# Regrouping the down projection's 128-row blocks into more Winograd pairs (six to eight), with the tile placement and stop flags adjusted

A Trainium2 kernel in Tile, reviewed for correctness before it was run.

## The reference

~~~python
import math
import jax, jax.numpy as jnp
from jax import lax
import numpy as np
D_MODEL = 1024
BATCH = 1
SEQ = 256
DEPTH = 1
HEAD_DIM = 64
A_HEADS = 6
IDX_HEADS = 8
IDX_DIM = 64
A_TOPK_MAX = 256
A_Q_BLOCK = 128
B_SLOTS = 4
B_PATTERNS = ((128, 1), (512, 4), (2048, 16))
B_GROUPS = 3
B_PAD = 2048
B_Q_BLOCK = 64
C_HEADS = 6
C_BLOCK = 256
C_TOPK = 3
C_Q_CHUNK = 32
N_BUCKETS = 32
MAX_DISTANCE = 2048
N_BIAS_HEADS = A_HEADS + B_GROUPS * B_SLOTS + C_HEADS
D_FF = 4 * D_MODEL
PLE_DIM = 256
N_BRANCH = 3
ALPHA = (2 * DEPTH) ** 0.25
BETA = (8 * DEPTH) ** -0.25
LN_EPS = 1e-5
NEG = -1e30
IN_WIDTHS = (
    A_HEADS * HEAD_DIM, HEAD_DIM, HEAD_DIM,
    IDX_HEADS * IDX_DIM, IDX_DIM, IDX_HEADS,
    B_GROUPS * B_SLOTS * HEAD_DIM, B_SLOTS * HEAD_DIM, B_SLOTS * HEAD_DIM,
    C_HEADS * HEAD_DIM, C_HEADS * HEAD_DIM, C_HEADS * HEAD_DIM,
)
D_IN = sum(IN_WIDTHS)
SPLIT_POINTS = tuple(int(c) for c in np.cumsum(IN_WIDTHS)[:-1])
kernel_name = "hybrid_dsa_dilated_moba_deepnorm"
def layer_norm(x, g, b):
    xf = x.astype(jnp.float32)
    mu = jnp.mean(xf, axis=-1, keepdims=True)
    var = jnp.mean(jnp.square(xf - mu), axis=-1, keepdims=True)
    return ((xf - mu) * lax.rsqrt(var + LN_EPS) * g + b).astype(x.dtype)
def rel_bucket(dist):
    n = jnp.maximum(dist, 0)
    max_exact = N_BUCKETS // 2
    nf = jnp.maximum(n, 1).astype(jnp.float32)
    large = max_exact + (jnp.log(nf / max_exact) / math.log(MAX_DISTANCE / max_exact)
                         * (N_BUCKETS - max_exact)).astype(jnp.int32)
    large = jnp.minimum(large, N_BUCKETS - 1)
    return jnp.where(n < max_exact, n, large)
def masked_softmax(logits, mask):
    return jax.nn.softmax(jnp.where(mask, logits.astype(jnp.float32), NEG), axis=-1)
def dsa_mixer(q, k, v, iq, ik, iw, bias_tab):
    bsz, s_len = q.shape[0], q.shape[1]
    topk = min(A_TOPK_MAX, s_len // 4)
    scale = HEAD_DIM ** -0.5
    iscale = IDX_DIM ** -0.5
    kpos = jnp.arange(s_len)
    qloc = jnp.arange(A_Q_BLOCK)
    def block(t0):
        qb = lax.dynamic_slice_in_dim(q, t0, A_Q_BLOCK, axis=1)
        iqb = lax.dynamic_slice_in_dim(iq, t0, A_Q_BLOCK, axis=1)
        iwb = lax.dynamic_slice_in_dim(iw, t0, A_Q_BLOCK, axis=1)
        tpos = t0 + qloc
        sc = jnp.einsum('bqhd,bsd->bqhs', iqb, ik) * iscale
        index = jnp.einsum('bqh,bqhs->bqs', iwb, jax.nn.relu(sc)).astype(jnp.float32)
        causal = kpos[None, :] <= tpos[:, None]
        index = jnp.where(causal[None], index, -jnp.inf)
        _, sel = lax.top_k(index, topk)
        ksel = jax.vmap(lambda kb, ib: kb[ib])(k, sel)
        vsel = jax.vmap(lambda vb, ib: vb[ib])(v, sel)
        dist = tpos[None, :, None] - sel
        bias = jnp.moveaxis(bias_tab[rel_bucket(dist)], -1, 2)
        logits = jnp.einsum('bqhd,bqkd->bqhk', qb, ksel).astype(jnp.float32) * scale + bias
        probs = masked_softmax(logits, (dist >= 0)[:, :, None, :])
        return jnp.einsum('bqhk,bqkd->bqhd', probs.astype(v.dtype), vsel)
    starts = jnp.arange(s_len // A_Q_BLOCK) * A_Q_BLOCK
    out = lax.map(block, starts)
    return jnp.moveaxis(out, 0, 1).reshape(bsz, s_len, A_HEADS * HEAD_DIM)
def dilated_mixer(q, k, v, bias_tab):
    bsz, s_len = q.shape[0], q.shape[1]
    scale = HEAD_DIM ** -0.5
    kp = jnp.pad(k, ((0, 0), (B_PAD, 0), (0, 0), (0, 0)))
    vp = jnp.pad(v, ((0, 0), (B_PAD, 0), (0, 0), (0, 0)))
    qloc = jnp.arange(B_Q_BLOCK)
    def block(t0):
        qb = lax.dynamic_slice_in_dim(q, t0, B_Q_BLOCK, axis=1)
        tpos = t0 + qloc
        maxes, denoms, outs = [], [], []
        for g, (win, dil) in enumerate(B_PATTERNS):
            offs = jnp.arange(win // dil + 1) * dil
            kc = lax.dynamic_slice_in_dim(kp, t0 + B_PAD - win, B_Q_BLOCK + win, axis=1)
            vc = lax.dynamic_slice_in_dim(vp, t0 + B_PAD - win, B_Q_BLOCK + win, axis=1)
            lidx = qloc[:, None] + win - offs[None, :]
            kg = kc[:, lidx]
            vg = vc[:, lidx]
            bias = bias_tab[rel_bucket(offs), g * B_SLOTS:(g + 1) * B_SLOTS].T
            logits = jnp.einsum('bqhd,bqjhd->bqhj', qb[:, :, g], kg).astype(jnp.float32) * scale + bias
            valid = (tpos[:, None] - offs[None, :]) >= 0
            logits = jnp.where(valid[None, :, None, :], logits, NEG)
            m = jnp.max(logits, axis=-1, keepdims=True)
            e = jnp.exp(logits - m)
            den = jnp.sum(e, axis=-1, keepdims=True)
            outs.append(jnp.einsum('bqhj,bqjhd->bqhd', (e / den).astype(v.dtype), vg))
            maxes.append(m)
            denoms.append(den)
        m_all = jnp.stack(maxes)
        wts = jnp.stack(denoms) * jnp.exp(m_all - jnp.max(m_all, axis=0, keepdims=True))
        wts = wts / jnp.sum(wts, axis=0, keepdims=True)
        return jnp.sum(wts.astype(v.dtype) * jnp.stack(outs), axis=0)
    starts = jnp.arange(s_len // B_Q_BLOCK) * B_Q_BLOCK
    out = lax.map(block, starts)
    return jnp.moveaxis(out, 0, 1).reshape(bsz, s_len, B_SLOTS * HEAD_DIM)
def moba_mixer(q, k, v, bias_tab):
    bsz, s_len, n_h, dh = q.shape
    scale = dh ** -0.5
    nblk = -(-s_len // C_BLOCK)
    pad = nblk * C_BLOCK - s_len
    kp = jnp.pad(k, ((0, 0), (0, pad), (0, 0), (0, 0)))
    vp = jnp.pad(v, ((0, 0), (0, pad), (0, 0), (0, 0)))
    kb = kp.reshape(bsz, nblk, C_BLOCK, n_h, dh)
    k_mean = jnp.mean(kb, axis=2)
    kbh = jnp.moveaxis(kb, 3, 1)
    vbh = jnp.moveaxis(vp.reshape(bsz, nblk, C_BLOCK, n_h, dh), 3, 1)
    ntop = min(C_TOPK, nblk)
    bi = jnp.arange(bsz)[:, None, None, None]
    hi = jnp.arange(n_h)[None, None, :, None]
    tab_h = bias_tab.T
    kin = jnp.arange(C_BLOCK)
    qloc = jnp.arange(C_Q_CHUNK)
    def chunk(t0):
        qc = lax.dynamic_slice_in_dim(q, t0, C_Q_CHUNK, axis=1)
        tpos = t0 + qloc
        cur = t0 // C_BLOCK
        gate = jnp.einsum('bqhd,bnhd->bqhn', qc, k_mean).astype(jnp.float32)
        gate = jnp.where(jnp.arange(nblk) < cur, gate, -jnp.inf)
        _, sel = lax.top_k(gate, ntop)
        ksel = kbh[bi, hi, sel]
        vsel = vbh[bi, hi, sel]
        dist_sel = tpos[None, :, None, None, None] - (sel[..., None] * C_BLOCK + kin)
        bias_sel = tab_h[hi[..., None], rel_bucket(dist_sel)]
        l_sel = jnp.einsum('bqhd,bqhnkd->bqhnk', qc, ksel).astype(jnp.float32) * scale + bias_sel
        valid_sel = jnp.broadcast_to((sel < cur)[..., None], l_sel.shape)
        kown = lax.dynamic_slice_in_dim(kp, cur * C_BLOCK, C_BLOCK, axis=1)
        vown = lax.dynamic_slice_in_dim(vp, cur * C_BLOCK, C_BLOCK, axis=1)
        dist_own = tpos[:, None] - (cur * C_BLOCK + kin)[None, :]
        bias_own = jnp.moveaxis(bias_tab[rel_bucket(dist_own)], -1, 1)[None]
        l_own = jnp.einsum('bqhd,bkhd->bqhk', qc, kown).astype(jnp.float32) * scale + bias_own
        valid_own = jnp.broadcast_to((dist_own >= 0)[None, :, None, :], l_own.shape)
        n_sel = ntop * C_BLOCK
        logits = jnp.concatenate([l_sel.reshape(bsz, C_Q_CHUNK, n_h, n_sel), l_own], axis=-1)
        mask = jnp.concatenate([valid_sel.reshape(bsz, C_Q_CHUNK, n_h, n_sel), valid_own], axis=-1)
        probs = masked_softmax(logits, mask).astype(v.dtype)
        p_sel = probs[..., :n_sel].reshape(bsz, C_Q_CHUNK, n_h, ntop, C_BLOCK)
        p_own = probs[..., n_sel:]
        return (jnp.einsum('bqhnk,bqhnkd->bqhd', p_sel, vsel)
                + jnp.einsum('bqhk,bkhd->bqhd', p_own, vown))
    starts = jnp.arange(s_len // C_Q_CHUNK) * C_Q_CHUNK
    out = lax.map(chunk, starts)
    return jnp.moveaxis(out, 0, 1).reshape(bsz, s_len, n_h * dh)
def setup_inputs(seed: int = 0) -> dict:
    key = jax.random.key(seed)
    ks = jax.random.split(key, 20)
    def nrm(k, shape, fan_in, gain=1.0):
        return jax.random.normal(k, shape, jnp.float32) * (gain * fan_in ** -0.5)
    def small(k, shape, s=0.02):
        return jax.random.normal(k, shape, jnp.float32) * s
    a_w = A_HEADS * HEAD_DIM
    b_w = B_SLOTS * HEAD_DIM
    c_w = C_HEADS * HEAD_DIM
    return {
        "x": jax.random.normal(ks[0], (BATCH, SEQ, D_MODEL), jnp.float32),
        "p": jax.random.normal(ks[1], (DEPTH, BATCH, SEQ, PLE_DIM), jnp.float32),
        "w_in": nrm(ks[2], (DEPTH, D_MODEL, D_IN), D_MODEL),
        "w_gate": nrm(ks[3], (DEPTH, D_MODEL, N_BRANCH * D_MODEL), D_MODEL),
        "w_br_a": nrm(ks[4], (DEPTH, a_w, D_MODEL), a_w, BETA),
        "w_br_b": nrm(ks[5], (DEPTH, b_w, D_MODEL), b_w, BETA),
        "w_br_c": nrm(ks[6], (DEPTH, c_w, D_MODEL), c_w, BETA),
        "w_out": nrm(ks[7], (DEPTH, D_MODEL, D_MODEL), D_MODEL, BETA),
        "ln1_g": 1.0 + small(ks[8], (DEPTH, D_MODEL)),
        "ln1_b": small(ks[9], (DEPTH, D_MODEL)),
        "w_up": nrm(ks[10], (DEPTH, D_MODEL, D_FF), D_MODEL, BETA),
        "w_down": nrm(ks[11], (DEPTH, D_FF, D_MODEL), D_FF, BETA),
        "w_ple_gate": nrm(ks[12], (DEPTH, D_MODEL, D_MODEL), D_MODEL),
        "w_ple": nrm(ks[13], (DEPTH, PLE_DIM, D_MODEL), PLE_DIM, BETA),
        "ln2_g": 1.0 + small(ks[14], (DEPTH, D_MODEL)),
        "ln2_b": small(ks[15], (DEPTH, D_MODEL)),
        "rel_bias": small(ks[16], (N_BUCKETS, N_BIAS_HEADS), 0.1),
    }
def reference(x, p, w_in, w_gate, w_br_a, w_br_b, w_br_c, w_out, ln1_g, ln1_b,
              w_up, w_down, w_ple_gate, w_ple, ln2_g, ln2_b, rel_bias):
    bsz, s_len, _ = x.shape
    bias_a = rel_bias[:, :A_HEADS]
    bias_b = rel_bias[:, A_HEADS:A_HEADS + B_GROUPS * B_SLOTS]
    bias_c = rel_bias[:, A_HEADS + B_GROUPS * B_SLOTS:]
    for i in range(DEPTH):
        proj = x @ w_in[i]
        aq, ak, av, iq, ik, iw, bq, bk, bv, cq, ck, cv = jnp.split(proj, SPLIT_POINTS, axis=-1)
        o_a = dsa_mixer(aq.reshape(bsz, s_len, A_HEADS, HEAD_DIM), ak, av,
                        iq.reshape(bsz, s_len, IDX_HEADS, IDX_DIM), ik, iw, bias_a)
        o_b = dilated_mixer(bq.reshape(bsz, s_len, B_GROUPS, B_SLOTS, HEAD_DIM),
                            bk.reshape(bsz, s_len, B_SLOTS, HEAD_DIM),
                            bv.reshape(bsz, s_len, B_SLOTS, HEAD_DIM), bias_b)
        o_c = moba_mixer(cq.reshape(bsz, s_len, C_HEADS, HEAD_DIM),
                         ck.reshape(bsz, s_len, C_HEADS, HEAD_DIM),
                         cv.reshape(bsz, s_len, C_HEADS, HEAD_DIM), bias_c)
        gates = jax.nn.sigmoid(x @ w_gate[i]).reshape(bsz, s_len, N_BRANCH, D_MODEL)
        merged = (gates[:, :, 0] * (o_a @ w_br_a[i])
                  + gates[:, :, 1] * (o_b @ w_br_b[i])
                  + gates[:, :, 2] * (o_c @ w_br_c[i]))
        x = layer_norm(ALPHA * x + merged @ w_out[i], ln1_g[i], ln1_b[i])
        h = jnp.square(jax.nn.relu(x @ w_up[i])) @ w_down[i]
        ple = jax.nn.sigmoid(x @ w_ple_gate[i]) * (p[i] @ w_ple[i])
        x = layer_norm(ALPHA * x + h + ple, ln2_g[i], ln2_b[i])
    return x
_drawn_inputs = setup_inputs
def setup_inputs(seed=0):
    import zlib
    import numpy as np
    out = dict(_drawn_inputs(seed))
    spreads = {}
    factors = {'ln1_g': 23.368,
     'ln1_b': 22.182,
     'ln2_g': 23.767,
     'ln2_b': 23.732,
     'rel_bias': 8.0,
     'p': 3.133,
     'w_ple_gate': 4.668,
     'w_ple': 3.118}
    for name, (base, spread) in spreads.items():
        noise = np.random.default_rng([zlib.crc32(name.encode()), seed]).standard_normal(out[name].shape)
        drawn = base * np.exp(spread * noise) if base else spread * noise
        out[name] = __import__('jax').numpy.asarray(drawn.astype(out[name].dtype))
    for name, factor in factors.items():
        out[name] = (out[name] * factor).astype(out[name].dtype)
    return out
~~~

## The kernel before

This version passed the check below.

~~~python
import math
from contextlib import ExitStack
import numpy as np
import concourse.bass as bass
import concourse.tile as tile
from concourse import mybir
from concourse._compat import with_exitstack
from concourse.masks import make_identity
F32 = mybir.dt.float32
F32R = mybir.dt.float32r
ALU = mybir.AluOpType
AF = mybir.ActivationFunctionType
AX = mybir.AxisListType
PSUM = bass.MemoryType.PSUM
DRAM = bass.MemoryType.DRAM
D = 1024
S = 256
KT = D // 128
DH = 64
N_BUCKETS = 32
MAX_DISTANCE = 2048
N_BIAS = 24
TOPK = 64
ALPHA = 2.0 ** 0.25
EPS = 1e-5
NEG = -1e30
GONE = -3e38
N_U = 384
COPIES = 23
AQ, AK, AV, IQ, IK, IW, BQ, BK, BV, CQ, CK, CV = (
    0, 384, 448, 512, 1024, 1088, 1096, 1864, 2120, 2376, 2760, 3144)
AHEAD = 4
FIRST = 4
DV = 640
TASKS = ("4 va 5 g 6 7 g 8 g g 9 g 10 11 g 12 g g vb g 13 14 g g 15 16 g g 17 18 g g "
         "19 g c 20 g c g c 21 g c g c g c g g g c c a a a a o o o o").split()
class Weights:
    def __init__(self, tc, raw, part):
        self.tc, self.nc = tc, tc.nc
        self.raw, self.part = raw, part
        self.units, self.done, self.parts, self.after = [], 0, {}, ()
        self.subs, self.copies, self.loads = [], [], []
    def add(self, src, n, hi=None, lo=None, stage=None, by="v", urgent=0, at=(0, 0)):
        i = len(self.units)
        self.units.append((src, n, hi, lo, stage, by, urgent, at))
        return i
    def _split(self, u):
        nc = self.nc
        src, n, hi, lo, r, by, _, at = self.units[u]
        if callable(src):
            r = src()
        elif r is None:
            r = self.raw.tile([128, 1024], F32, name="raw", tag="raw")[:, :n]
        if not callable(src):
            self.loads.append(nc.sync.dma_start(r, src).ins)
        if hi is None:
            hi = self.part.tile([128, 1152], F32R, name="whi", tag="whi")[:, at[0]:at[0] + n]
            lo = self.part.tile([128, 1152], F32R, name="wlo", tag="wlo")[:, at[1]:at[1] + n]
        self.copies.append(nc.scalar.copy(hi, r).ins)
        cut = ((nc.vector, slice(None)),) if by == "v" else (
            (nc.vector, slice(0, by * n // 1024)), (nc.gpsimd, slice(by * n // 1024, n)))
        for e, c in cut:
            i = e.tensor_tensor(lo[:, c], r[:, c], hi[:, c].bitcast(F32), op=ALU.subtract)
        self.subs.append(i.ins)
        self.parts[u] = (hi, lo)
    def get(self, i, ahead=AHEAD):
        while self.done <= min(i + ahead, len(self.units) - 1):
            with ExitStack() as held:
                held.enter_context(self.tc.high_priority(offset=self.units[self.done][6]))
                ins = self.after
                if self.units[self.done][2] is not None:
                    ins = (*ins, self.copies[-1], self.subs[-1])
                for x in ins:
                    held.enter_context(self.tc.issue_after(x))
                self._split(self.done)
            self.done += 1
        return self.parts.pop(i)
@with_exitstack
def hybrid_layer(ctx: ExitStack, tc: tile.TileContext, x0, xn, pT, wqk, wva, wvb, wg, wbc, wba,
                 wout, wup, wdn, wpg, wple, lnrow, rel, onehot, pick, out):
    nc = tc.nc
    pe, act, dve, pool = nc.tensor, nc.scalar, nc.vector, nc.gpsimd
    keep = ctx.enter_context(tc.tile_pool(name="keep", bufs=1))
    raw = ctx.enter_context(tc.tile_pool(name="raw", bufs=5))
    part = ctx.enter_context(tc.tile_pool(name="part", bufs=5))
    queries = ctx.enter_context(ExitStack())
    qpool = queries.enter_context(tc.tile_pool(name="q", bufs=8))
    dram = ctx.enter_context(tc.tile_pool(name="dr", bufs=1, space=DRAM))
    mm = ctx.enter_context(tc.tile_pool(name="mm", bufs=3, space=PSUM))
    banks = ctx.enter_context(tc.tile_pool(name="banks", bufs=1, space=PSUM))
    W = Weights(tc, raw, part)
    def turns(ids):
        while True:
            for i in ids:
                yield banks.tile([128, 512], F32, name=f"b{i}", tag=f"b{i}")
    ps_s, ps_t, ps_v, ps_a = turns((0, 1, 2)), turns((3,)), turns((4,)), turns((0, 1, 3, 2, 4))
    ident = keep.tile([128, 128], F32, name="ident")
    make_identity(nc, ident)
    half = keep.tile([128, 1], F32, name="half")
    warm = keep.tile([128, 1], F32, name="warm")
    ph = keep.tile([128, 2, S], F32R, name="ph")
    pl = keep.tile([128, 2, S], F32R, name="pl")
    pool.memset(half, -0.5)
    with tc.high_priority(offset=1000):
        act.activation(warm, half, AF.Exp)
    t = banks.tile([128, 512], F32, name="b4", tag="b4")
    for _ in range(13):
        pe.transpose(t[:, 0:128], ident, ident)
    pin = tc.keep_in_program_order
    def prod(ps, a, b, first, last, hold=False, more=False):
        i = pe.matmul(ps, lhsT=a[0], rhs=b[0], start=first, stop=False, skip_group_check=more)
        if hold:
            pin(i)
        pe.matmul(ps, lhsT=a[0], rhs=b[1], start=False, stop=False, skip_group_check=more)
        pe.matmul(ps, lhsT=a[1], rhs=b[0], start=False, stop=last, skip_group_check=more)
    def gemm(ps, units, xs, k=0):
        for u in units:
            hi, lo = W.get(u)
            for o in range(0, hi.shape[1], 128):
                prod(ps, (hi[:, o:o + 128], lo[:, o:o + 128]), xs[k], k == 0, k == len(xs) - 1)
                k += 1
    mid = ctx.enter_context(ExitStack())
    pm = mid.enter_context(tc.tile_pool(name="pm", bufs=1))
    one = ctx.enter_context(ExitStack())
    right = lambda n, b: one.enter_context(tc.tile_pool(name=n, bufs=b, side="right"))
    p1, k1, kp = (right(n, b) for n, b in (("p1", 1), ("k1", 2), ("kp", 3)))
    xh = p1.tile([128, KT, S], F32R, name="xh")
    xl = p1.tile([128, KT, S], F32R, name="xl")
    xs = [(xh[:, k], xl[:, k]) for k in range(KT)]
    n_u = [0]
    def add(*a, at=(0, 0)):
        i = n_u[0]
        n_u[0] += 1
        return W.add(*a, by=DV if i < 58 else "v", at=at)
    G = pm.tile([128, 24, S], F32, name="G")
    u_q = [[] for _ in range(FIRST)]
    u_g, u_bc, u_ba, u_out = [], [], [], []
    for t in TASKS:
        if t == "va":
            u_va = [add(wva[i], 656) for i in range(4)]
        elif t == "vb":
            u_vb = [add(wvb[i], 768) for i in range(4)]
        elif t in "gcao":
            u, w, n = {"g": (u_g, wg, 1024), "c": (u_bc, wbc, 640), "a": (u_ba, wba, 768),
                       "o": (u_out, wout, 1024)}[t]
            u.append([add(w[len(u)], n, at=(8, 8) if t in "ca" else (0, 0))])
        else:
            u_q.append([add(wqk[int(t) - FIRST], 1024)])
    def toeplitz(h0, step):
        t = tp.tile([128, 3, 256], F32, name="T", tag="T")
        for i in range(3):
            nc.sync.dma_start(t[:, i], bass.AP(
                tensor=tabd.tensor,
                offset=tabd.offset + (h0 + i * step) * COPIES * N_U + 127,
                ap=[[N_U - 16, 8], [N_U - 1, 16], [1, 256]]))
        return t
    pts = [p1.tile([128, 2, 384], F32R, name=f"pt{i}") for i in range(2)]
    idx = p1.tile([128, 384], F32, name="idx")
    am = p1.tile([128, 384], F32, name="am")
    pool.memset(idx, 0.0)
    pool.affine_select(idx[:, 0:128], idx[:, 0:128], pattern=[[-1, 128]], compare_op=ALU.is_ge,
                       fill=NEG, base=0, channel_multiplier=1)
    pool.affine_select(idx[:, 128:384], idx[:, 128:384], pattern=[[-1, 256]],
                       compare_op=ALU.is_ge, fill=NEG, base=128, channel_multiplier=1)
    QC = (slice(0, 128), slice(128, 384))
    def mmbank(shape):
        t = mm.tile([128, 512], F32, name="mm", tag="mm")
        return t[:, 0:256] if shape == 256 else t
    last = [None]
    banks_first = [False]
    def freed(*ins):
        if banks_first[0]:
            W.after = tuple(i.ins for i in ins)
        return ins[0].ins
    def q_pair(ps, scale=-0.125):
        q = qpool.tile([128, 2, S], F32R, name="q", tag="q")
        last[0] = freed(
            act.mul(q[:, 0], ps, scale),
            dve.scalar_tensor_tensor(q[:, 1], ps, scale, q[:, 0].bitcast(F32), op0=ALU.mult,
                                     op1=ALU.subtract))
        return q
    def k_pair(a, b=None):
        k = (kp if b is None else k1).tile([128, 2, S], F32R, name="k", tag="k")
        for d, ps in ((slice(0, 128), a),) if b is None else ((slice(0, 64), a),
                                                             (slice(64, 128), b)):
            freed(act.copy(k[d, 0], ps),
                  dve.tensor_tensor(k[d, 1], ps, k[d, 0].bitcast(F32), op=ALU.subtract))
        return k
    n_g, n_c = [0], [0]
    def fill(what):
        for w in what:
            if w == "g":
                ps = mmbank(256)
                gemm(ps, u_g[n_g[0]], xs)
                freed(act.activation(G[:, n_g[0]], ps, AF.Tanh, scale=0.5))
                n_g[0] += 1
                continue
            f = n_c[0]
            n_c[0] += 1
            hi, lo = W.get(u_bc[f][0])
            ps = mmbank(512).rearrange("p (i s) -> p i s", i=2)
            for i, (k0, k1) in enumerate(((3, 5), (5, 8))):
                for k in range(k0, k1):
                    c = slice((k - 3) * 128, (k - 2) * 128)
                    prod(ps[:, i], (hi[:, c], lo[:, c]), (op[:, k, 0], op[:, k, 1]), k == k0,
                         k == k1 - 1)
            g = G[:, 3 * f + 1:3 * f + 3]
            freed(dve.scalar_tensor_tensor(g, g, 1.0, ps, op0=ALU.add, op1=ALU.mult))
            dve.tensor_tensor(g[:, 0], g[:, 0], g[:, 1], op=ALU.add)
    def feat(f):
        ps = mmbank(256)
        gemm(ps, u_q[f], xs)
        if f > 4:
            next(side, None)
        return ps
    def logits(k, *qs):
        ss = [next(ps_s if n < 3 else ps_t)[:, 0:384] for n in range(2 * len(qs))]
        with tc.high_priority(offset=500):
            for b in range(2):
                c = slice(b * 128, (b + 1) * 128)
                for n, q in enumerate(qs):
                    for i, (x, y) in enumerate(((1, 0), (0, 0), (0, 1))):
                        for h in (1, 0):
                            d = slice(64 * h, 64 * h + 64)
                            m = pe.matmul(ss[2 * n + h][:, QC[b]], lhsT=q[d, x, c],
                                          rhs=k[d, y, 0:128 * (b + 1)], start=i == 0, stop=i == 2)
                            if b or n or i or not h:
                                tc.keep_in_program_order(m)
        return ss
    V = p1.tile([128, 2, 11, 128], F32R, name="V")
    iw = p1.tile([128, 2, 8], F32, name="iw")
    op = pm.tile([128, 8, 2, S], F32R, name="op")
    def values(units, n, h0, heads, withiw):
        pss = [mmbank(512) for _ in range(2)]
        for i in range(4):
            hi, lo = W.get(units[i])
            for j in range(2):
                k = 2 * i + j
                c = slice(j * n, (j + 1) * n)
                for b in range(2):
                    t = slice(b * 128, (b + 1) * 128)
                    prod(pss[b][:, :n], (xh[:, k, t], xl[:, k, t]), (hi[:, c], lo[:, c]),
                         k == 0, k == KT - 1)
        v_out(pss, n, h0, heads, withiw)
    def v_out(pss, n, h0, heads, withiw):
        for b in range(2):
            src = pss[b][:, :heads * DH].rearrange("p (h d) -> p h d", d=DH)
            if withiw:
                act.copy(iw[:, b], pss[b][:, heads * DH:n])
            freed(act.copy(V[:, b, h0:h0 + heads, 0:DH], src),
                  dve.tensor_tensor(V[:, b, h0:h0 + heads, DH:128], src,
                                    V[:, b, h0:h0 + heads, 0:DH].bitcast(F32), op=ALU.subtract))
    n_pt = [0]
    def attend(P, vh, o, h):
        pt = pts[n_pt[0] % 2]
        n_pt[0] += 1
        t = next(ps_t)[:, 0:384]
        for i in range(3):
            pe.transpose(t[:, 128 * i:128 * i + 128], P[:, 128 * i:128 * i + 128], ident)
        act.copy(pt[:, 0], t)
        dve.tensor_tensor(pt[:, 1], t, pt[:, 0].bitcast(F32), op=ALU.subtract)
        v = next(ps_v).rearrange("p (a s) -> p a s", a=2)
        pe.matmul(v, lhsT=V[:, 0, vh], rhs=pt[:, :, 0:256], start=True, stop=False)
        pe.matmul(v[:, :, 128:256], lhsT=V[:, 1, vh], rhs=pt[:, :, 256:384], start=False, stop=True)
        x = wk2.tile([64, 2, S], F32, name="ov", tag="ov")
        act.copy(x, v[64:128])
        dve.tensor_tensor(x, v[0:64], x, op=ALU.add)
        dve.tensor_tensor(o[64 * h:64 * h + 64], x[:, 0], x[:, 1], op=ALU.add)
    def pair_out(o, kt):
        act.copy(op[:, kt, 0], o)
        dve.tensor_tensor(op[:, kt, 1], o, op[:, kt, 0].bitcast(F32), op=ALU.subtract)
    def scale_rows(P, den):
        r = sm.tile([128, 2], F32, name="r", tag="r")
        dve.reciprocal(r, den)
        for b in range(2):
            act.mul(P[:, QC[b]], P[:, QC[b]], r[:, b:b + 1])
    def head(s, t0, t1, vh, o, h):
        e = wk.tile([128, 384], F32, name="e", tag="e")
        mx = sm.tile([128, 2], F32, name="mx", tag="mx")
        den = sm.tile([128, 2], F32, name="den", tag="den")
        for b, t in enumerate((t0, t1)):
            dve.tensor_tensor_reduce(e[:, QC[b]], s[h][:, QC[b]], t, op0=ALU.add, op1=ALU.min,
                                     scale=1.0, scalar=-GONE, accum_out=mx[:, b:b + 1])
        for b in range(2):
            act.activation(e[:, QC[b]], e[:, QC[b]], AF.Exp, bias=mx[:, b:b + 1], scale=-1.0,
                           accum_out=den[:, b:b + 1])
        scale_rows(e, den)
        attend(e, vh, o, h)
    def slots(qs, k, Ts, vh, o, adds, two):
        es = [wk2.tile([128, 3, 384], F32, name="eb", tag="eb") for _ in range(2)]
        mxs = [sm.tile([128, 2, 3], F32, name="mxb", tag="mxb") for _ in range(2)]
        for g in range(3):
            if two and g == 0:
                s = logits(k, qs[1], qs[0])
                s, ss = s[2:], s[:2]
            else:
                s = ss if two and g == 1 else logits(k, qs[g])
            for h in range(2):
                for b, t in enumerate((Ts[h][:, g, 128:256], Ts[h][:, g, :])):
                    dve.tensor_tensor_reduce(es[h][:, g, QC[b]], s[h][:, QC[b]], t, op0=ALU.add,
                                             op1=ALU.min, scale=1.0, scalar=-GONE,
                                             accum_out=mxs[h][:, b, g:g + 1])
        for h in range(2):
            e = es[h]
            m = sm.tile([128, 2], F32, name="mx", tag="mx")
            den = sm.tile([128, 2], F32, name="den", tag="den")
            dve.tensor_reduce(m, mxs[h], axis=AX.X, op=ALU.min)
            for b in range(2):
                act.activation(e[:, :, QC[b]], e[:, :, QC[b]], AF.Exp, bias=m[:, b:b + 1],
                               scale=-1.0, accum_out=den[:, b:b + 1])
            adds.tensor_tensor(e[:, 0], e[:, 0], e[:, 1], op=ALU.add)
            adds.tensor_tensor(e[:, 0], e[:, 0], e[:, 2], op=ALU.add)
            scale_rows(e[:, 0], den)
            attend(e[:, 0], vh + h, o, h)
    def bias_table():
        relt = wk.tile([36, N_BIAS], F32, name="relt", tag="e")
        oh = wk.tile([36, N_U], F32, name="oh", tag="e")
        pool.dma_start(oh, onehot)
        pool.dma_start(relt[0:N_BUCKETS], rel)
        pool.dma_start(relt[N_BUCKETS:], pick)
        tab_ps = next(ps_v)
        pe.matmul(tab_ps[:N_BIAS, :N_U], lhsT=relt, rhs=oh, start=True, stop=True)
        tab = wk.tile([N_BIAS, N_U], F32, name="tab", tag="e")
        act.copy(tab, tab_ps[:N_BIAS, :N_U])
        return tab
    with ExitStack() as begin:
        st = begin.enter_context(tc.tile_pool(name="st", bufs=1, side="right"))
        sh, sl = (st.tile([128, KT, FIRST * 128], F32R, name=n) for n in ("sh", "sl"))
        g0 = G.rearrange("p i s -> p (i s)").rearrange("p (k c) -> p k c", k=KT)
        cut = [((0, 384), (384, 768)) if k == 0 else ((0, 768),) for k in range(KT)]
        with tc.high_priority(offset=1000):
            for k in range(KT):
                for i, (a, b) in enumerate(cut[k]):
                    e = nc.scalar if i else nc.sync
                    e.dma_start(g0[:, k, a:b], x0[k, :, a:b])
            for k in range(KT):
                act.copy(xh[:, k], g0[:, k, 0:S])
                for a, b in cut[k]:
                    a = max(a, S)
                    act.copy(sh[:, k, a - S:b - S], g0[:, k, a:b])
                dve.tensor_tensor(xl[:, k], g0[:, k, 0:S], xh[:, k].bitcast(F32), op=ALU.subtract)
                dve.tensor_tensor(sl[:, k], g0[:, k, S:], sh[:, k].bitcast(F32), op=ALU.subtract)
        first = [next(ps_s if f < 3 else ps_t)[:, 0:S] for f in range(FIRST)]
        for k in range(KT):
            for i, (w, x) in enumerate(((sh, xh), (sh, xl), (sl, xh))):
                for f in range(FIRST):
                    pe.matmul(first[f], lhsT=w[:, k, 128 * f:128 * f + 128], rhs=x[:, k],
                              start=k == i == 0, stop=k == KT - 1 and i == 2)
        iq = [q_pair(ps, 0.125) for ps in first]
    tp, wk, wk2, sm = (right(n, b) for n, b in (("tp", 3), ("wk", 3), ("wk2", 2), ("sm", 6)))
    tab = bias_table()
    ps = feat(4)
    kI, kA = k_pair(ps[0:64], ps[0:64]), k_pair(ps[64:128], ps[64:128])
    tabd = dram.tile([N_BIAS, COPIES, N_U], F32, name="tabd")
    with tc.issue_after(last[0]):
        act.dma_start(tabd, tab[:, None, :].to_broadcast([N_BIAS, COPIES, N_U]))
    values(u_va, 328, 0, 5, True)
    for j in range(4):
        s = s[2:] if j % 2 else logits(kI, iq[j], iq[j + 1])
        r = wk2.tile([128, 768], F32, name="ri", tag="eb")
        r = r.rearrange("p (h k) -> p h k", h=2)
        for h in range(2):
            act.activation(r[:, h], s[h], AF.Relu)
            n = 2 * j + h
            dve.scalar_tensor_tensor(idx[:, QC[1]], r[:, h, QC[1]], iw[:, 1, n:n + 1],
                                     idx[:, QC[1]], op0=ALU.mult, op1=ALU.add)
            act.mul(r[:, h, QC[0]], r[:, h, QC[0]], iw[:, 0, n:n + 1])
            pool.tensor_tensor(idx[:, QC[0]], idx[:, QC[0]], r[:, h, QC[0]], op=ALU.add)
    def topk():
        for r in range(TOPK // 8):
            for b in range(2):
                m8 = sm.tile([128, 8], F32, name="m8", tag="m8")
                dve.max(m8, idx[:, QC[b]])
                dve.match_replace(idx[:, QC[b]], in_to_replace=m8, in_values=idx[:, QC[b]],
                                  imm_value=GONE)
            yield
        dve.tensor_scalar(am, idx, -2e38, -NEG, op0=ALU.is_gt, op1=ALU.mult)
    side = topk()
    def opair():
        return wk2.tile([128, S], F32, name="o", tag="o")
    for j in range(2):
        ps = feat(5 + 4 * j)
        k = k_pair(ps)
        fill("g")
        qs = []
        for g in range(3):
            qs.append(q_pair(feat(6 + 4 * j + g)))
            if g:
                fill("g")
        o = opair()
        Ts = [toeplitz(6 + 2 * j + h, 4) for h in range(2)]
        slots(qs, k, Ts, 1 + 2 * j, o, (pool, dve)[j], j == 0)
        pair_out(o, 3 + j)
        banks_first[0] = True
        fill("g")
    pr = wk2.tile([128, 2, S], F32, name="pr", tag="eb")
    nc.sync.dma_start(pr, pT)
    act.copy(ph, pr)
    dve.tensor_tensor(pl, pr, ph.bitcast(F32), op=ALU.subtract)
    values(u_vb, 384, 5, 6, False)
    fill("g")
    for j in range(3):
        ps = feat(13 + 2 * j)
        k = k_pair(ps)
        q = q_pair(feat(14 + 2 * j))
        s = logits(k, q)
        o = opair()
        for h in range(2):
            n = 2 * j + h
            if n % 3 == 0:
                T = toeplitz(18 + n, 1)
            head(s, T[:, n % 3, 128:256], T[:, n % 3], 5 + n, o, h)
            fill("g")
        pair_out(o, 5 + j)
    for _ in side:
        pass
    T = None
    q = q_pair(feat(19))
    for j in range(3):
        s = logits(kA, q)
        o = opair()
        for h in range(2):
            n = 2 * j + h
            if n % 3 == 0:
                T = toeplitz(n, 1)
            ta = wk.tile([128, 384], F32, name="ta", tag="ta")
            with tc.issue_after(W.subs[-3]):
                pool.tensor_tensor(ta[:, 0:128], T[:, n % 3, 128:256], am[:, 0:128], op=ALU.add)
                pool.tensor_tensor(ta[:, 128:384], T[:, n % 3], am[:, 128:384], op=ALU.add)
            head(s, ta[:, 0:128], ta[:, 128:384], 0, o, h)
            if h and j < 2:
                q = q_pair(feat(20 + j))
            fill("gc")
        pair_out(o, j)
    fill("gggcc")
    W.after = ()
    one.close()
    p2 = ctx.enter_context(tc.tile_pool(name="p2", bufs=1, side="right", reuse_waits="tile"))
    store = p2.tile([128, 16384], F32R, name="store")
    X = p2.tile([128, 2, D], F32, name="X", tag="X")
    PL = p2.tile([128, 2, D], F32, name="PL", tag="PL")
    p2.tile([128, 72], F32, name="pad")
    wo = store[:, 0:8192].rearrange("p (k a c) -> p k a c", k=4, a=2)
    u_out = [u[0] for u in u_out]
    u_out += [add(wout[4 + i], 1024, wo[:, i, 0], wo[:, i, 1]) for i in range(4)]
    u_ple = [add(wple[i], 1024) for i in range(2)]
    u_pg = [add(wpg[i], 1024) for i in range(8)]
    u_up = [[add(wup[i], 1024, at=(0, 8))] for i in range(32)]
    H = (slice(0, 512), slice(512, 1024))
    class Wide:
        def __init__(self, units, stat, cut=(H, H)):
            self.units, self.stat, self.cut, self.ws = units, stat, cut, {}
            self.acc = [[next(ps_a) for _ in H] for _ in range(2)]
        def get(self, k, ahead=AHEAD):
            if k not in self.ws:
                self.ws[k] = W.get(self.units[k], ahead)
        def go(self, acc, k, b, cs, first, last, hold=False, more=False):
            hi, lo = self.ws[k]
            prod(acc, self.stat(k, b), (hi[:, cs], lo[:, cs]), k == first, k == last, hold, more)
        def step(self, k, ahead=AHEAD, bs=(0, 1), last=None, whole=None):
            self.get(k, ahead)
            for b in bs:
                for c, cs in enumerate(H):
                    end = (whole or len(self.units)) if cs in self.cut[b] else last
                    self.go(self.acc[b][c], k, b, cs, 0, end - 1)
        def finish(self, ks, done, spare):
            for k in ks:
                self.ws[k] = W.get(self.units[k], min(AHEAD, ks[-1] - k + spare))
            for b in range(2):
                for c, cs in enumerate(self.cut[b]):
                    whole = cs in H
                    acc = self.acc[b][c] if whole else mmbank(256)
                    for k in ks:
                        self.go(acc, k, b, cs, 0 if whole else ks[0], ks[-1])
                    done(b, c, acc)
    T2 = (slice(0, 128), slice(128, 256))
    mt = []
    def merge(p):
        hi, lo = W.get(u_ba[p][0])
        ps = mmbank(512).rearrange("p (f s) -> p f s", f=2)
        for f in range(2):
            for k in range(3):
                c = slice((3 * f + k) * 128, (3 * f + k + 1) * 128)
                prod(ps[:, f], (hi[:, c], lo[:, c]), (op[:, k, 0], op[:, k, 1]), k == 0, k == 2)
        g6 = G[:, 6 * p:6 * p + 6].rearrange("p (f i) s -> p f i s", f=2)
        g = g6[:, :, 0]
        dve.scalar_tensor_tensor(g, g, 1.0, ps, op0=ALU.add, op1=ALU.mult)
        dve.tensor_tensor(g, g, g6[:, :, 1], op=ALU.add)
        for f in range(2):
            o = 8192 + 512 * (2 * p + f)
            m = store[:, o:o + 512].rearrange("p (a s) -> p a s", a=2)
            act.mul(m[:, 0], g[:, f], 0.5)
            dve.scalar_tensor_tensor(m[:, 1], g[:, f], 0.5, m[:, 0].bitcast(F32), op0=ALU.mult,
                                     op1=ALU.subtract)
            mt.append(m)
    outp = Wide(u_out, lambda k, b: (mt[k][:, 0, T2[b]], mt[k][:, 1, T2[b]]))
    for p in range(4):
        merge(p)
    for k in range(4):
        outp.step(k)
    mid.close()
    queries.close()
    p3 = ctx.enter_context(tc.tile_pool(name="p3", bufs=1, reuse_waits="tile"))
    w2 = ctx.enter_context(tc.tile_pool(name="w2", bufs=2, reuse_waits="tile"))
    s2 = ctx.enter_context(tc.tile_pool(name="s2", bufs=4, reuse_waits="tile"))
    more = p3.tile([128, 4096], F32R, name="more")
    Y = p3.tile([128, 2, D], F32, name="Y")
    x1 = p3.tile([128, 2, KT, 2, 128], F32R, name="x1", tag="x1")
    rows1 = p3.tile([128, 2, D], F32, name="rows", tag="rows")
    def row_load(t, i):
        act.dma_start(t, lnrow[i:i + 2].rearrange("r d -> (r d)").partition_broadcast(128)
                      .rearrange("p (r d) -> p r d", r=2))
    act.dma_start(X, xn)
    row_load(rows1, 0)
    st = {}
    def stats(y, b, c, n):
        if c == 0:
            st[b] = s2.tile([128, 3, 6], F32, name="st", tag="st")
        pin(dve.bn_stats(st[b][:, c], y))
        if c < n - 1:
            return None
        mv = s2.tile([128, 2], F32, name="mv", tag="mv")
        rs = s2.tile([128, 1], F32, name="rs", tag="rs")
        pin(dve.bn_aggr(mv, st[b][:, 0:n]))
        pin(dve.tensor_scalar(rs, mv[:, 1:2], EPS, None, op0=ALU.add))
        pool.tensor_tensor(rs, rs, half, op=ALU.pow)
        return mv, rs
    def norm1(dst, y, mr, rows, cs):
        return dve.scalar_tensor_tensor(dst, y, mr[0][:, 0:1], rows[:, 0, cs], op0=ALU.subtract,
                                        op1=ALU.mult)
    def norm2(dst, mr, rows, cs):
        return dve.scalar_tensor_tensor(dst, dst, mr[1], rows[:, 1, cs], op0=ALU.mult,
                                        op1=ALU.add)
    mr, pt = {}, {}
    def n1(b, c):
        pin(norm1(Y[:, b, H[c]], Y[:, b, H[c]], mr[b], rows1, H[c]))
    def n2(b, c):
        return pin(norm2(Y[:, b, H[c]], mr[b], rows1, H[c]))
    def ln1(b, c, acc):
        y = Y[:, b, H[c]]
        pin(dve.scalar_tensor_tensor(y, X[:, b, H[c]], ALPHA, acc, op0=ALU.mult, op1=ALU.add))
        if (b, c) == (1, 0):
            n2(0, 0)
        mr[b] = stats(y, b, c, 2)
        if (b, c) == (0, 1):
            n1(0, 0)
    def turn(b, c, ps):
        pt[b, c] = ps = ps.rearrange("p (k t) -> p k t", t=128)
        for k in range(4):
            pin(pe.transpose(ps[:, k], Y[:, b, (4 * c + k) * 128:(4 * c + k + 1) * 128], ident))
        return act.copy(x1[:, b, 4 * c:4 * c + 4, 0], ps)
    def low(b, c):
        k = slice(4 * c, 4 * c + 4)
        return pin(dve.tensor_tensor(x1[:, b, k, 1], pt[b, c], x1[:, b, k, 0].bitcast(F32),
                                     op=ALU.subtract))
    outp.finish((4, 5, 6, 7), ln1, 5)
    wp = [W.get(u, 0) for u in u_ple]
    for i in range(4):
        if i == 3:
            turn(0, 0, next(ps_a))
            low(0, 0)
        b, cs = i // 2, H[i % 2]
        t = slice(b * 128, (b + 1) * 128)
        ps = mmbank(512)
        for k in range(2):
            prod(ps, (ph[:, k, t], pl[:, k, t]), (wp[k][0][:, cs], wp[k][1][:, cs]),
                 k == 0, k == 1, True)
        act.mul(PL[:, b, cs], ps, 0.5)
    def ple(b, c, acc):
        sg = w2.tile([128, D], F32, name="sg", tag="a8")[:, 0:512]
        act.activation(sg, acc, AF.Tanh, scale=0.5)
        p = PL[:, b, H[c]]
        dve.scalar_tensor_tensor(p, sg, 1.0, p, op0=ALU.add, op1=ALU.mult)
        dve.scalar_tensor_tensor(acc, Y[:, b, H[c]], ALPHA, p, op0=ALU.mult, op1=ALU.add)
    pg = Wide(u_pg, lambda k, b: (x1[:, b, k, 0], x1[:, b, k, 1]))
    def gate(k, b, c):
        pg.get(k, 0)
        pg.go(pg.acc[b][c], k, b, H[c], 0, 7, True)
    def split(k, *after):
        W.after = after
        pg.get(k, 0)
    n1(1, 0)
    n2(1, 0)
    n1(0, 1)
    gate(0, 0, 0)
    gate(0, 0, 1)
    gate(1, 0, 0)
    i0 = turn(1, 0, mmbank(512))
    i1 = low(1, 0)
    gate(1, 0, 1)
    split(2, i0.ins, i1.ins)
    for k in range(2):
        for c in range(2):
            gate(k, 1, c)
    n2(0, 1)
    n1(1, 1)
    i1 = n2(1, 1)
    split(3, i1.ins)
    split(4, i1.ins)
    for b in range(2):
        for c in range(2):
            gate(2, b, c)
    i0 = [turn(b, 1, mmbank(512)) for b in range(2)]
    i1 = [low(b, 1) for b in range(2)]
    W.after = i0[1].ins, i1[1].ins
    pg.get(5)
    W.after = ()
    for k in range(3, 8):
        pg.step(k)
    for b in range(2):
        for c in range(2):
            ple(b, c, pg.acc[b][c])
    SEQ = ((0, 1), 2, 3, (4, 5), 6, 7, (8, 9), 10, 11, (12, 13), 14, 15, (16, 17), 18, 19,
           (20, 21), 22, 23, 24, 25)
    LATE = range(26, 32)
    PAIRS = [k for k in SEQ if isinstance(k, tuple)]
    hT, at, room = {}, 0, 0
    for k in (*SEQ, *LATE):
        i = PAIRS.index(k) if k in PAIRS else -1
        n = 512 if i < 0 else 1792
        if i in (0, 1):
            t = p2.tile([128, 2048], F32R, name=("X", "PL")[i], tag=("X", "PL")[i])[:, 0:n]
        elif i in (2, 3) or k == 2:
            t = more[:, room:room + n]
            room += n
        else:
            t = store[:, at:at + n]
            at += n
        hT[k] = t.rearrange("p (a c) -> p a c", a=2)
    assert at <= 16384 and room <= 4096
    wr, wt = {}, {}
    def load(i):
        wr[i] = r = xr[:, i % 2] if i else p3.tile([128, 2, D], F32, name="rows", tag="rows")
        k1, k2 = PAIRS[i]
        nc.sync.dma_start(r[:, 0], wdn[k1])
        for h in range(2):
            nc.sync.dma_start(r[:, 1, H[h]], wdn[k2, :, H[1 - h]])
    def form(i):
        t = p3.tile([128, 2, D], F32, name="rows", tag="rows") if i % 2 else Y
        wt[i] = t = t.rearrange("p b d -> p (b d)")
        r = wr[i].rearrange("p b d -> p (b d)")
        dve.tensor_tensor(t[:, 0:1024], r[:, 512:1536], r[:, 0:1024], op=ALU.subtract)
        dve.tensor_tensor(r[:, 512:1024], r[:, 1024:1536], t[:, 0:512], op=ALU.subtract)
        dve.tensor_tensor(t[:, 1024:1536], r[:, 1536:2048], r[:, 512:1024], op=ALU.subtract)
    def last_part(i):
        r = wt[i][:, 1024:1536]
        if 0 < i < len(PAIRS) - 2:
            later.append(i + 2)
        return r
    later = []
    u_dn = {}
    for k in (*SEQ, *LATE):
        if k in PAIRS:
            i = PAIRS.index(k)
            u_dn[k] = [add(f, n) for f, n in (
                (lambda i=i: wr[i][:, 1], 1024), (lambda i=i: wt[i][:, 0:1024], 1024),
                (lambda i=i: wr[i][:, 0], 1024), (lambda i=i: last_part(i), 512))]
        elif k < 30:
            u_dn[k] = [add(wdn[k], 1024)]
    def relu2(dst, ps):
        dve.tensor_reduce(dst, ps.rearrange("p b a t -> p b t a"), axis=AX.X, op=ALU.add)
        act.activation(dst, dst, AF.Relu)
        act.activation(dst, dst, AF.Square)
    half_of = {k: p for p in PAIRS for k in p}
    a8 = spare = None
    for f in range(32):
        if f == 16:
            with tc.issue_after(W.loads[-1]):
                load(0)
            with tc.issue_after(W.subs[-1]):
                form(0)
        ps = mmbank(512).rearrange("p (b a t) -> p b a t", b=2, a=2)
        hi, lo = W.get(u_up[f][0])
        cs = [slice(k * 128, (k + 1) * 128) for k in range(KT)]
        for k, c in enumerate(cs):
            pe.matmul(ps, lhsT=hi[:, c], rhs=x1[:, :, k], start=k == 0, stop=False)
        for k, c in enumerate(cs):
            pe.matmul(ps[:, :, 0], lhsT=lo[:, c], rhs=x1[:, :, k, 0], start=False,
                      stop=k == KT - 1)
        if f not in half_of:
            spare = f % 2 == 0
            q = (p3.tile([128, 2, 128], F32, name="q1", tag="q1") if spare else
                 w2.tile([128, 8, 128], F32, name="a8", tag="a8")[:, 0:2])
            relu2(q, ps)
            q = q.rearrange("p b t -> p (b t)")
            act.copy(hT[f][:, 0], q)
            dve.tensor_tensor(hT[f][:, 1], q, hT[f][:, 0].bitcast(F32), op=ALU.subtract)
            continue
        j = half_of[f].index(f)
        if j == 0:
            a8 = w2.tile([128, 8, 128], F32, name="a8", tag="a8")
        relu2(a8[:, 2 * j:2 * j + 2], ps)
        if j == 0:
            continue
        a21, a11, a22, a12, *sums = (a8[:, j] for j in range(8))
        pool.tensor_tensor(sums[0], a21, a22, op=ALU.add)
        pool.tensor_tensor(sums[1], sums[0], a11, op=ALU.subtract)
        pool.tensor_tensor(sums[2], a11, a21, op=ALU.subtract)
        pool.tensor_tensor(sums[3], a12, sums[1], op=ALU.subtract)
        h = hT[half_of[f]]
        q = a8[:, 1:8].rearrange("p j t -> p (j t)")
        act.copy(h[:, 0], q)
        dve.tensor_tensor(h[:, 1], q, h[:, 0].bitcast(F32), op=ALU.subtract)
    xr = p3.tile([128, 2, 2, D], F32, name="xr", tag="x1")
    for i in (1, 2):
        load(i)
        form(i)
    P = {2: pg.acc[1][0], 3: pg.acc[1][1], 4: pg.acc[0][0], 8: pg.acc[0][1], 7: next(ps_a)}
    P.update((i, mmbank(512)) for i in (5, 1, 6))
    fresh = {1, 5, 6, 7}
    def onto(i, a, b, end=False):
        prod(P[i], a, b, i in fresh, end, more=True)
        fresh.discard(i)
    def weights(u):
        w = W.get(u)
        while later:
            i = later.pop(0)
            load(i)
            form(i)
        return w
    def plain(k, w, ids, end=False):
        for i in ids:
            b, c = {2: (1, 0), 3: (1, 1), 4: (0, 0), 8: (0, 1)}[i]
            t, cs = slice(128 * b, 128 * b + 128), H[c]
            onto(i, (hT[k][:, 0, t], hT[k][:, 1, t]), (w[0][:, cs], w[1][:, cs]), end)
    TERMS = ((2, 2, 1), (3, 6, 0)), ((7, 5, 1), (5, 3, 0)), ((1, 0, 0), (6, 4, 1)), ((4, 1, 0),)
    for k in SEQ[:-2]:
        if k not in PAIRS:
            plain(k, weights(u_dn[k][0]), (3, 2, 4, 8), k == 23)
            continue
        for u, terms in zip(u_dn[k], TERMS):
            hi, lo = weights(u)
            for i, a, c in terms:
                a = slice(128 * a, 128 * a + 128)
                onto(i, (hT[k][:, 0, a], hT[k][:, 1, a]), (hi[:, H[c]], lo[:, H[c]]),
                     k == PAIRS[-1] and i in (1, 5, 6, 7))
    def plus(o, a, b):
        dve.tensor_tensor(o, a, b, op=ALU.add)
    rows2 = p3.tile([128, 2, D], F32, name="rows", tag="rows")
    row_load(rows2, 2)
    p1, p5, v2, v3 = (Y[:, i // 2, H[i % 2]] for i in range(4))
    v = w2.tile([128, D], F32, name="a8", tag="a8")
    v4, v35 = (v[:, h] for h in H)
    act.copy(p1, P[1])
    act.copy(p5, P[5])
    plus(v2, P[6], p1)
    plus(v3, P[7], v2)
    plus(P[4], P[4], v3)
    plus(v35, v3, p5)
    plus(P[8], P[8], v35)
    plus(v4, v2, p5)
    w24 = [W.get(u_dn[k][0], 25 - k) for k in (24, 25)]
    for k, w in zip((24, 25), w24):
        plain(k, w, (3, 2), k == 25)
    plus(P[2], P[2], p1)
    CUT = H, (H[0], slice(512, 768), slice(768, 1024))
    ends = [mmbank(256) for _ in CUT[1][1:]]
    for i, acc in enumerate(ends):
        c = slice(256 * i, 256 * i + 256)
        plus(acc, P[3][:, c], v4[:, c])
    for i in (4, 8):
        for k, w in zip((24, 25), w24):
            plain(k, w, (i,))
    def ln2(b, c, acc):
        cs = CUT[b][c]
        mr = stats(acc, b, c, len(CUT[b]))
        if b and c < 2:
            act.copy(Y[:, 1, cs], acc)
        if c < len(CUT[b]) - 1:
            return
        if b:
            norm1(X[:, 1, 0:768], Y[:, 1, 0:768], mr, rows2, slice(0, 768))
            norm1(X[:, 1, cs], acc, mr, rows2, cs)
        else:
            for i, h in enumerate(H):
                norm1(X[:, 0, h], accs[0][i], mr, rows2, h)
        for cs in H if b == 0 else (slice(0, 640), slice(640, 1024)):
            norm2(X[:, b, cs], mr, rows2, cs)
            nc.sync.dma_start(out[b * 128:(b + 1) * 128, cs], X[:, b, cs])
    xw = p3.tile([128, 2, 2, D], F32R, name="xw", tag="x1")
    for i in range(2):
        u_dn[30 + i] = [add(wdn[30 + i], 1024, xw[:, i, 0], xw[:, i, 1])]
    X = p2.tile([128, 2, D], F32, name="X", tag="X")
    ws = {k: W.get(u_dn[k][0], min(AHEAD, 31 - k)) for k in LATE}
    accs = (P[4], P[8]), (P[2], *ends)
    for b in range(2):
        t = slice(128 * b, 128 * b + 128)
        for c, cs in enumerate(CUT[b]):
            for k in LATE:
                hi, lo = ws[k]
                prod(accs[b][c], (hT[k][:, 0, t], hT[k][:, 1, t]), (hi[:, cs], lo[:, cs]), False,
                     k == 31, more=True)
            ln2(b, c, accs[b][c])
def _buckets():
    n = np.arange(S)
    nf = np.maximum(n, 1).astype(np.float32)
    half = N_BUCKETS // 2
    large = half + (np.log(nf / np.float32(half)) / np.float32(math.log(MAX_DISTANCE / half))
                    * np.float32(N_BUCKETS - half)).astype(np.int32)
    return np.where(n < half, n, np.minimum(large, N_BUCKETS - 1))
def _shape_constants():
    oh = np.zeros((N_BUCKETS + 4, N_U), np.float32)
    d = 255 - np.arange(N_U)
    ok = d >= 0
    oh[_buckets()[d[ok]], np.nonzero(ok)[0]] = -1.0
    oh[N_BUCKETS, ~ok] = -NEG
    for g, (win, dil) in enumerate(((128, 1), (512, 4), (2048, 16))):
        oh[N_BUCKETS + 1 + g, ~(ok & (d <= win) & (d % dil == 0))] = -NEG
    pick = np.zeros((4, N_BIAS), np.float32)
    pick[0, 0:6] = pick[0, 18:24] = 1.0
    for g in range(3):
        pick[1 + g, 6 + 4 * g:10 + 4 * g] = 1.0
    return oh, pick
def _cols(w, cols):
    w = w[:, cols]
    n = w.shape[1] // 128
    kt = w.shape[0] // 128
    return w.reshape(kt, 128, n, 128).transpose(2, 1, 0, 3).reshape(n, 128, kt * 128)
def _layout(x, p, w_in, w_gate, w_br_a, w_br_b, w_br_c, w_out, ln1_g, ln1_b, w_up, w_down,
            w_ple_gate, w_ple, ln2_g, ln2_b, rel_bias):
    x = x[0]
    w_in = w_in[0]
    ar = lambda o, n: np.arange(o, o + n)
    pair = lambda base, j: ar(base + 128 * j, 128)
    iq = np.concatenate([pair(IQ, j) for j in range(4)])
    feats = []
    feats.append(np.concatenate([ar(IK, 64), ar(AK, 64)]))
    for j in range(2):
        feats.append(pair(BK, j))
        feats += [ar(BQ + g * 256 + j * 128, 128) for g in range(3)]
    for j in range(3):
        feats += [pair(CK, j), pair(CQ, j)]
    feats += [pair(AQ, j) for j in range(3)]
    va = np.concatenate([ar(AV, 64), ar(BV, 256), ar(IW, 8)])
    vb = ar(CV, 384)
    def moving(w, j):
        n = w.shape[1]
        kt = w.shape[0] // 128
        return w.reshape(kt // j, j, 128, n).transpose(0, 2, 1, 3).reshape(kt // j, 128, j * n)
    gate = np.concatenate([ar(b * D + f * 128, 128) for f in range(8) for b in range(3)])
    br = np.concatenate([w_br_a[0], w_br_b[0], w_br_c[0]], axis=0)
    br = _cols(br, np.arange(D))
    oh, pick = _shape_constants()
    arrays = {
        "x0": np.concatenate([x.T.reshape(KT, 128, S), w_in[:, iq].reshape(KT, 128, 512)], axis=2),
        "xn": x.reshape(2, 128, D).transpose(1, 0, 2),
        "pT": p[0, 0].T.reshape(2, 128, S).transpose(1, 0, 2),
        "wqk": _cols(w_in, np.concatenate(feats)),
        "wva": moving(w_in[:, va], 2),
        "wvb": moving(w_in[:, vb], 2),
        "wg": _cols(w_gate[0], gate),
        "wbc": br[:, :, 384:],
        "wba": br[:, :, :384].reshape(4, 2, 128, 384).transpose(0, 2, 1, 3).reshape(4, 128, 768),
        "wout": w_out[0].reshape(8, 128, D),
        "wup": _cols(w_up[0], np.arange(4 * D)),
        "wdn": w_down[0].reshape(32, 128, D),
        "wpg": w_ple_gate[0].reshape(8, 128, D),
        "wple": w_ple[0].reshape(2, 128, D),
        "lnrow": np.stack([ln1_g[0], ln1_b[0], ln2_g[0], ln2_b[0]]),
        "rel": rel_bias,
        "onehot": oh,
        "pick": pick,
    }
    return {n: np.ascontiguousarray(a) for n, a in arrays.items()}
def kernel(**inputs):
    import concourse.bacc as bacc
    from concourse.bass_utils import run_bass_kernel_spmd
    laid = _layout(**{n: np.asarray(a) for n, a in inputs.items()})
    nc = bacc.Bacc("TRN2", target_bir_lowering=False, num_devices=1)
    arrays, args = {}, []
    for n, a in laid.items():
        arrays[f"in_{n}_dram"] = a
        args.append(nc.dram_tensor(f"in_{n}_dram", a.shape, F32, kind="ExternalInput").ap())
    args.append(nc.dram_tensor("out_0_dram", (S, D), F32, kind="ExternalOutput").ap())
    with tile.TileContext(nc, schedule_with_timeline_sim=True) as tc:
        hybrid_layer(tc, *args)
    r = run_bass_kernel_spmd(nc, [arrays], core_ids=[0])
    return np.asarray(r.results[0]["out_0_dram"]).reshape(1, S, D)
~~~

## The change

The down projection multiplies some pairs of hidden blocks with a seven-product Winograd scheme and the rest plainly. This version raises the pairs from six to eight by alternating one plain block with one pair, starting with plain block 0, so fewer matmuls are needed. Block 0 takes the small piece of `more` that block 2 had, the scratch tile for plain blocks is picked by a new rule, and the closing flag on block 23 is dropped because 23 now belongs to a pair.

~~~diff
--- before.py
+++ after.py
@@ -609,19 +609,19 @@
         pg.step(k)
     for b in range(2):
         for c in range(2):
             ple(b, c, pg.acc[b][c])
-    SEQ = ((0, 1), 2, 3, (4, 5), 6, 7, (8, 9), 10, 11, (12, 13), 14, 15, (16, 17), 18, 19,
-           (20, 21), 22, 23, 24, 25)
+    SEQ = (0, (1, 2), 3, (4, 5), 6, (7, 8), 9, (10, 11), 12, (13, 14), 15, (16, 17), 18, (19, 20),
+           21, (22, 23), 24, 25)
     LATE = range(26, 32)
     PAIRS = [k for k in SEQ if isinstance(k, tuple)]
     hT, at, room = {}, 0, 0
     for k in (*SEQ, *LATE):
         i = PAIRS.index(k) if k in PAIRS else -1
         n = 512 if i < 0 else 1792
         if i in (0, 1):
             t = p2.tile([128, 2048], F32R, name=("X", "PL")[i], tag=("X", "PL")[i])[:, 0:n]
-        elif i in (2, 3) or k == 2:
+        elif i in (2, 3) or k == 0:
             t = more[:, room:room + n]
             room += n
         else:
             t = store[:, at:at + n]
@@ -677,9 +677,9 @@
         for k, c in enumerate(cs):
             pe.matmul(ps[:, :, 0], lhsT=lo[:, c], rhs=x1[:, :, k, 0], start=False,
                       stop=k == KT - 1)
         if f not in half_of:
-            spare = f % 2 == 0
+            spare = f < 22 or f % 2
             q = (p3.tile([128, 2, 128], F32, name="q1", tag="q1") if spare else
                  w2.tile([128, 8, 128], F32, name="a8", tag="a8")[:, 0:2])
             relu2(q, ps)
             q = q.rearrange("p b t -> p (b t)")
@@ -725,9 +725,9 @@
             onto(i, (hT[k][:, 0, t], hT[k][:, 1, t]), (w[0][:, cs], w[1][:, cs]), end)
     TERMS = ((2, 2, 1), (3, 6, 0)), ((7, 5, 1), (5, 3, 0)), ((1, 0, 0), (6, 4, 1)), ((4, 1, 0),)
     for k in SEQ[:-2]:
         if k not in PAIRS:
-            plain(k, weights(u_dn[k][0]), (3, 2, 4, 8), k == 23)
+            plain(k, weights(u_dn[k][0]), (3, 2, 4, 8))
             continue
         for u, terms in zip(u_dn[k], TERMS):
             hi, lo = weights(u)
             for i, a, c in terms:
~~~

## The check

The check is the build for the chip, then a run in the instruction-level simulator with its race detector on. The run must end, and the outputs must be finite and agree with the reference within bounds. The ways it can end:

A. it passes
B. a data race: two accesses to the same memory (SBUF, PSUM or DRAM) that nothing orders, a PSUM bank conflict among them
C. a semaphore race: a wait that different increments can meet, or an increment or clear that is not ordered with a wait and can change what the wait sees
D. deadlock or hang: instructions wait on each other for ever, whether the build finds the cycle, the simulator stops, or the run times out
E. NaN or inf turns up in an output or on the way
F. wrong values: finite, but they differ from the reference by more than the check allows
G. a read of memory that was never written or still holds another tile's data, or an access out of bounds
H. the build refuses the kernel: no space, an operand or instruction that the hardware rules do not allow, or a check of the builder such as low-precision accumulation
I. the chip stops the program with an error

## The review, before the run

**Coverage.** The new `SEQ` plus `LATE` names blocks 0 to 31 once each. There are eight pairs, the last being (22, 23).

**Space.**
- `more` takes block 0 (512) and pairs 2 and 3 (2 × 1792), which is exactly 4096.
- `store` takes pairs 4 to 7 (7168) and 15 singles (7680), which is 14848 of 16384. Both asserts hold.
- Pairs 0 and 1 still reuse the `X` and `PL` slots after the reads in `ln1` and `ple`.

**Up loop.** The blocks of each pair are consecutive, so `a8` is opened at j = 0 and consumed at j = 1. `spare = f < 22 or f % 2` sends singles 0 to 21 to `q1`. Later singles alternate. Both tags are released normally, and there is no slot cycle.

**Weight staging, the least trusted place.** Pair i owns four lazy units: `wr[i][:, 1]`, `wt[i][:, 0:1024]`, `wr[i][:, 0]` and `last_part(i)`. The last one is `wt[i][:, 1024:1536]`. `form` uses `Y` for every even i, and `Y` is one persistent tile that never gets a new slot. So `form(2)` overwrites `wt[0]` in place, and it is safe only if all four units of pair 0 have been split before it is traced.

Let U be the unit of `u_up[31]`. `W.get(U)` with `AHEAD = 4` splits through U+4.
- Before: U+1 to U+4 were exactly the four units of pair (0, 1). The statement `for i in (1, 2): load(i); form(i)` came afterwards and was safe.
- Now: U+1 is `wdn[0]`. U+2, U+3 and U+4 are the first three units of pair (1, 2). `last_part(0)` is U+5 and has not been split.

After the up loop, `form(2)` writes `t[:, 1024:1536]` of `Y` with pair (7, 8)'s combination. Only then does `weights(u_dn[0][0])` advance the splitter to U+5, which reads `wt[0][:, 1024:1536]`. That read returns pair (7, 8)'s data.

Tile orders accesses as traced, so this read is ordered after the write. There is no race, no unwritten byte and no stale slot. The data are finite and simply belong to another pair.

**Size of the error.** The fourth unit feeds `((4, 1, 0),)`, so product a22 × (wrong block) goes into `P[4]`, which is rows 0–127, columns 0–511. It covers 128 of the 4096 contraction rows. Each combination is a signed sum of four weight blocks, so the difference of two has about 8 times one weight's variance. That gives about sqrt(128·8/4096) ≈ 0.5 of the typical spread of h. The layer norm statistics then carry some of it across those rows. No rounding bound hides this.

**Other pairs.** For i = 1 to 5, `last_part` appends i+2, and `weights` calls `load` and `form` only after that split. The `xr[:, i % 2]`, `rows` and `Y` buffers are therefore reused in order. Only pair 0 relies on the lookahead count. The `rows` tile of `wr[0]` is safe too: U+2 and U+4 are split before `form(1)` takes the slot.

**Tail.** Pair 7 is odd, so `rows2` waits for the splits that read `wt[7]`. `Y` was last used by pair 6 and is free for `p1` to `v3`.

**PSUM flags.** `P[1]`, `P[5]`, `P[6]` and `P[7]` still close on `PAIRS[-1]`. `P[4]` and `P[8]` are now read by `plus` without a preceding stop. `onto` passes `more=True`, hence `skip_group_check`, on every one of these matmuls. The Trainium skill's page on PSUM says the last-matmul flag has no observable effect and a synchronised mid-group read is allowed. A builder or simulator complaint here is a small risk.

**Races and hangs.** The changed code adds no manual semaphores, and the `issue_after` edges at f == 16 are unchanged.

Chances: A 4, B 1, C 1, D 3, E 1, F 85, G 2, H 3, I 0.

Forecast: F

## The result

The version gave wrong values.

~~~text
output 0 (1, 256, 1024): relative error 2.263e-01 (under 2e-2 is asked for); farthest at (0, 77, 29): -17.688005447387695 for 45.022274017333984
~~~

## Why

**The fault.** The new order `SEQ = (0, (1, 2), 3, (4, 5), ...` begins with a plain block. The staging of pair index 0 worked only if that pair came first.

A pair adds four units. The first three read `wr[i][:, 1]`, `wt[i][:, 0:1024]` and `wr[i][:, 0]`. The fourth reads `wt[i][:, 1024:1536]` through `last_part(i)`. The lambdas are evaluated only when `_split` reaches them, and `W.get` with `AHEAD = 4` splits four units past the one requested.

`form` takes `p3.tile(...)` for odd i and `Y` for even i. `Y` is a single tile, so `wt[0]` and `wt[2]` are the same bytes.

**Order of events.** Let U be the unit of `u_up[31]`.

1. Loop trip f = 31 calls `W.get(U)`, which splits through U+4. In the passing version U+1 to U+4 were all four units of pair (0, 1). Now U+1 is `wdn[0]` and U+2 to U+4 are the first three units of pair (1, 2). `last_part(0)` is U+5 and stays unsplit.
2. `for i in (1, 2): load(i); form(i)` runs. Index 2 is now pair (7, 8). `form(2)` writes its `t` combinations into `Y`, including `t[:, 1024:1536]`.
3. The down loop asks for `weights(u_dn[0][0])`. That splits U+5, which reads `Y[..., 1024:1536]` through `wt[0]` and gets pair (7, 8)'s combination.

The read follows the write in code order, and Tile enforces that order. The bytes are written and the tile is live, so neither the race detector nor the tracking of unwritten memory has anything to report.

**The number.** The fourth unit feeds only `((4, 1, 0),)`: activation slice 1 (a22, which is block 2 for rows 0–127) into `P[4]`, that is `pg.acc[0][0]`, rows 0–127 and columns 0–511. The farthest element, (0, 77, 29), lies inside that quadrant.

Expanding `form` gives a fourth combination that is a signed sum of four weight blocks. Swapping one pair's for another's leaves an error of about sqrt(128·8/4096) = 0.5 of the spread of h in one quadrant of four. Averaged in root mean square over the output, that is about 0.25, if h dominates the sum being normalised. The report says 2.263e-01. How the check defines relative error is not printed, so this is agreement in size, not proof.

**Repair.** No repair is shown. The smallest one ties `form(2)` to the split of pair 0's fourth unit, as pairs 3 and up are already tied to theirs (not run):

- trace `load(i)` and `form(i)` before the down loop for index 1 only;
- let `last_part` append `i + 2` for i = 0 as well, so its test becomes `i < len(PAIRS) - 2`.

Then `weights(u_dn[0][0])` splits U+5 first and runs `load(2)` and `form(2)` afterwards. The first unit of pair 2 comes seven units after U+5, so `form(2)` is still traced before that unit is split. This removes the cause. Putting a pair first in `SEQ` would also restore the old coincidence, but it would leave the hidden dependence on `AHEAD`.

**Not involved.** The `k == 0` placement in `more`, the new `spare` rule and the dropped `k == 23` flag are not on this path. The `store` and `more` totals (14848 and 4096) fit.

**Not settled.** A single worst point is printed. No run isolates pair 0, so a second, smaller error elsewhere is not excluded.

## On a chip

Yes: the wrong operand is fixed by the order in which the code traces `form(2)` and the split of `last_part(0)`, so a chip would multiply the same wrong weights and return finite, wrong rows without an error. This rests on the code; nothing shown was run on a chip.

## The review in hindsight

The review was right about both the cause and the letter. The deciding step was counting units past `u_up[31]`: "`last_part(0)` is U+5 and has not been split". It joined that count to the fact that `form` writes even pairs into the persistent `Y`.

It then followed the unit through `TERMS` to `P[4]` and named rows 0–127, columns 0–511. The reported worst element, (0, 77, 29), falls there. The estimate of about 0.5 of the spread of h in that quadrant also fits the reported size.

It separated this from a race or a stale slot by noting that the read is traced after the write, so the accesses are ordered and only the content is wrong. No real flaw shows. It listed the missing stop on `P[4]` and `P[8]` as a small risk, and the report shows no complaint about it.

## What to carry to other kernels

When a prefetcher evaluates its sources lazily, reordering the work list can change which sources have been read by the time a shared buffer is refilled. Recount, with unit numbers, every refill that is not tied to the read it depends on. Look first at the start of the sequence, where a fixed preload may rely on the lookahead reaching exactly the right unit. A framework that orders accesses as traced will faithfully keep a wrong order, and where the bytes are written and the tile is live, neither a race detector nor a written-bytes check has anything to report.
